# A change to a kernel

A Trainium2 kernel in raw Bass. Each change is traced through the code before it is run; then its result is given, and at the end why.

## The inputs

From the reference program:

~~~python
D_MODEL = 1024
BATCH = 1
SEQ = 256
DEPTH = 2
GRID_W = 64
CTX_LEN = 256
N_MIXERS = 2
N_ATTN_LAYERS = (DEPTH + 1) // 2
N_LRU_LAYERS = DEPTH // 2
HEAD_DIM = 64
N_HEADS = 16
N_KV_HEADS = 4
GROUP = N_HEADS // N_KV_HEADS
WINDOW = 128
ATTN_BLOCK = 128
ROPE_THETA = 10000.0
D_RNN = 1280
LRU_BLOCKS = 16
LRU_BLOCK_W = D_RNN // LRU_BLOCKS
CONV_W = 4
CONV_LEFT = 2
LRU_C = 8.0
N_EXPERTS = 64
TOP_K = 8
N_GROUPS = 8
TOPK_GROUPS = 4
D_EXPERT = 256
ROUTED_SCALE = 2.5
MOE_BLOCK = 128
RMS_EPS = 1e-6
kernel_name = 'hybrid_swa_sink_rglru_moe_dit'
~~~

The reference program's inputs, by name, type and shape:

~~~text
x: float32 [1, 256, 1024]
c: float32 [1, 1024]
ctx: float32 [1, 256, 1024]
c_ctx: float32 [1024]
ada_w: float32 [2, 1024, 6144]
ada_b: float32 [2, 6144]
norm1_g: float32 [2, 1024]
norm2_g: float32 [2, 1024]
attn_w_qkv: float32 [1, 1024, 1536]
attn_w_o: float32 [1, 1024, 1024]
attn_sink: float32 [1, 16]
lru_w_in: float32 [1, 1024, 2560]
lru_conv_w: float32 [1, 4, 1280]
lru_conv_b: float32 [1, 1280]
lru_wa: float32 [1, 2, 16, 80, 80]
lru_ba: float32 [1, 2, 1280]
lru_wx: float32 [1, 2, 16, 80, 80]
lru_bx: float32 [1, 2, 1280]
lru_lam: float32 [1, 2, 1280]
lru_w_out: float32 [1, 1280, 1024]
moe_router_w: float32 [2, 1024, 64]
moe_router_bias: float32 [2, 64]
moe_w_gate: float32 [2, 64, 1024, 256]
moe_w_up: float32 [2, 64, 1024, 256]
moe_w_down: float32 [2, 64, 256, 1024]
shared_w_gate: float32 [2, 1024, 256]
shared_w_up: float32 [2, 1024, 256]
shared_w_down: float32 [2, 256, 1024]
final_g: float32 [1024]
~~~

## The kernel

This version passes the check below. Parts that the changes do not touch are left out, as marked.

~~~python
import math
import concourse.bass as bass
from concourse import mybir
from contextlib import ExitStack
F32 = mybir.dt.float32
BF16 = mybir.dt.bfloat16
F32R = mybir.dt.float32r
I32 = mybir.dt.int32
U32 = mybir.dt.uint32
ALU = mybir.AluOpType
ACT = mybir.ActivationFunctionType
AX = mybir.AxisListType
P = 128
D = 1024
KD = D // P
SEQ = 256
CTX = 256
TOK = SEQ + CTX
LAT_TILES = SEQ // P
TILES = TOK // P
NMOD = 6
SH1, SC1, GATE1, SH2, SC2, GATE2 = range(NMOD)
# ... lines 23 to 26 left out
KV = 4
GROUP = HEADS // KV
HD = 64
QD = HEADS * HD
# ... lines 31 to 33 left out
SCALE = HD ** -0.5
NEG = -1e30
RNN = 1280
RB = 16
RW = RNN // RB
NB = RNN // P
HT = P // 2
def gate_tiles():
    tiles = []
    for j in range(RNN // HT):
        first, last = HT * j // RW * RW, (HT * j + HT - 1) // RW * RW + RW - 1
        tiles += [(j, k) for k in range(first // P, last // P + 1)]
    return tiles
GATE_TILES = gate_tiles()
# ... lines 48 to 73 left out
FIELD = {}
# ... lines 75 to 80 left out
    def __init__(self, eng, sem):
        self.eng, self.sem, self.n = eng, sem, 0
# ... lines 83 to 88 left out
class Core:
    def __init__(self, nc, stack, ins, table, out):
        self.nc, self.stack, self.ins, self.out = nc, stack, ins, out
        self.table_dram = table
        self.mod_rows = nc.dram_tensor("mod_rows", (2, 2, NMOD * D), F32, kind="Internal").ap()
        self.h2_rows = nc.dram_tensor("h2_rows", (TOK, D), F32, kind="Internal").ap()
        self.y_rows = nc.dram_tensor("y_rows", (TOK * TOPK, D), F32, kind="Internal").ap()
        self.mod_layer = 0
        self.sems = []
    def sem(self, name):
        self.sems.append(self.nc.alloc_semaphore(name=name))
        return self.sems[-1]
# ... lines 101 to 106 left out
    def mod_slots(self, first, n):
        return self.mods[:, first:first + n, :] if first < 8 else self.mods_rest[:, first - 8:first - 8 + n, :]
    def mod(self, t, m):
        return self.mod_slots(MOD_SLOT[self.mod_layer][t // LAT_TILES][m], 1)[:, 0, :]
    def mod_source(self, layer, stream, a, b):
        rows = self.mod_rows[layer, stream, a * D:b * D]
        return rows.partition_broadcast(P).rearrange("p (m d) -> p m d", d=D)
# ... lines 114 to 116 left out
class AdaGroups:
    W = 2 * D
    TILES = 4
    def __init__(self, g, tag, groups, bank, w, row, gains):
        self.g, self.groups, self.bank, self.bufs = g, groups, bank, len(w)
        self.count = len(groups) * KD
        self.w, self.row, self.gains = w, row, gains
        bufs = self.bufs
        self.w_in = [g.sem(f"{tag}_w_in{i}") for i in range(bufs)]
        self.small, self.used, self.added = g.sem(tag + "_small"), g.sem(tag + "_used"), g.sem(tag + "_added")
        self.ready, self.stored = g.sem(tag + "_ready"), g.sem(tag + "_stored")
    def scaled(self, n):
        part = self.groups[n][1]
# ... lines 130 to 132 left out
    def load_small(self, q):
        ins = self.g.ins
        for n, (layer, part) in enumerate(self.groups):
            for j in range(self.TILES):
                c0 = part * self.W + j * 512
# ... lines 138 to 143 left out
    def load(self, q, m):
        n, k = divmod(m, KD)
        layer, part = self.groups[n]
        if m >= self.bufs:
            q.wait_ge(self.used, m - self.bufs + 1)
        src = self.g.ins["ada_w"][layer].rearrange("(p k) n -> p k n", k=KD)[:, k, part * self.W:(part + 1) * self.W]
        q.dma_start(self.w[m % self.bufs], src).then_inc(self.w_in[m % self.bufs], 16)
    def project(self, pe, m):
        n, k = divmod(m, KD)
        if k == 0 and n:
            pe.wait_ge(self.added, n)
        pe.wait_ge(self.w_in[m % self.bufs], 16 * (m // self.bufs + 1))
        for j in range(self.TILES):
            last = pe.matmul(self.g.ps[32 * j:32 * j + 32, self.bank, :], self.g.cs[:, k, :], self.w[m % self.bufs][:, j * 512:(j + 1) * 512],
                             start=(k == 0), stop=(k == KD - 1))
        last.then_inc(self.used, 1)
    def finish(self, dve, n):
        dve.wait_ge(self.small, 16 * self.smalls())
        dve.wait_ge(self.used, KD * (n + 1))
        dve.tensor_tensor(self.row[:, n, :], self.g.ps[:, self.bank, :], self.row[:, n, :], ALU.add).then_inc(self.added, 1)
        dve.wait_ge(self.added, n + 1)
        if self.scaled(n):
            r = self.scaled(n)[0]
            dve.scalar_tensor_tensor(self.row[r, n, :], self.row[r, n, :], 1.0, self.gains[r, :], ALU.add, ALU.mult).then_inc(self.ready, 1)
        else:
            dve.sem_inc(self.ready, 1)
    def store(self, q, n):
        layer, part = self.groups[n]
        q.wait_ge(self.ready, n + 1)
        for s in range(2):
            for j in range(self.TILES):
                c0 = part * self.W + j * 512
                q.dma_start(self.g.mod_rows[layer, s:s + 1, c0:c0 + 512], self.row[32 * j + s:32 * j + s + 1, n, :]).then_inc(self.stored, 16)
    def wait_stored(self, q, n):
        q.wait_ge(self.stored, 16 * 2 * self.TILES * (n + 1))
def ada_phase(g):
    nc, ins = g.nc, g.ins
    with ExitStack() as st:
        sb = lambda n, s, d=F32: st.enter_context(nc.sbuf_tensor(n, s, d))
# ... lines 183 to 186 left out
        mod_in, x_in, consts = g.sem("mod_in0"), g.sem("x_in"), g.sem("consts")
        norm = NormRows(g, "n1", lambda t: g.mod(t, SH1), lambda t: g.mod(t, SC1))
        with nc.Block() as block:
            @block.sync
            def _(sp):
# ... lines 192 to 197 left out
                for stream in range(2):
                    sp.dma_start(g.mod_slots(2 * stream, 2), g.mod_source(0, stream, SH1, SC1 + 1)).then_inc(mod_in, 16)
# ... lines 200 to 206 left out
            def _(act):
# ... lines 208 to 213 left out
                for t in range(TILES):
                    norm.act(act, t)
            @block.tensor
            def _(pe):
                pe.wait_ge(c_silu, 2)
                for m in range(ada.count):
                    ada.project(pe, m)
            @block.vector
            def _(dve):
# ... lines 223 to 227 left out
                dve.tensor_copy(g.ident_bf[:], g.ident)
                dve.tensor_copy(g.mask_bf[:], g.field("mask"))
                dve.tensor_copy(g.before_bf[:], g.field("before"))
                ada.finish(dve, 0)
# ... lines 232 to 238 stand in the diff
        self.g, self.shift, self.gain = g, shift, gain
        self.squared, self.rooted = g.sem(tag + "_squared"), g.sem(tag + "_rooted")
        self.steps, self.ready = g.sem(tag + "_steps"), g.sem(tag + "_ready")
    def act(self, act, t):
        g = self.g
        act.activation(g.junk[:], g.x[:, t, :], ACT.Square, accum_out=g.sumsq[:, t:t + 1]).then_inc(self.squared, 1)
        act.wait_ge(self.squared, t + 1)
        act.activation(g.root[:, t:t + 1], g.sumsq[:, t:t + 1], ACT.Sqrt, bias=g.eps[:, 0:1], scale=1.0 / D).then_inc(self.rooted, 1)
    def dve(self, dve, t):
        g, h = self.g, self.g.h[:, t, :]
# ... lines 249 to 254 stand in the diff
            return
        rows.then_inc(self.steps, 1)
        dve.wait_ge(self.steps, 2 * t + 2)
        dve.tensor_tensor(h, h, self.shift(t), ALU.add).then_inc(self.ready, 1)
def qkv_phase(g, qT, kT, v):
    nc, ins = g.nc, g.ins
    PAIRS = HEADS // 2
    CH = 256
    NCH = QKV // CH
    HALF_Q = QD // 2
    with ExitStack() as st:
        sb = lambda n, s, d=F32: st.enter_context(nc.sbuf_tensor(n, s, d))
        h_hi = sb("n1_h_hi", [P, KD, TOK], F32R)
        h_lo = sb("n1_h_lo", [P, KD, TOK], F32R)
        w_hi = sb("qkv_w_hi", [P, 2, KD, CH], F32R)
        w_lo = sb("qkv_w_lo", [P, 2, KD, CH], F32R)
        w = qT[:].rearrange("p m c -> p (m c)").rearrange("p (q k c) -> p q k c", q=2, c=CH)
        qk = sb("qk", [P, TILES, QD + KVD])
        rot = g.h[:, 0, 0:CH]
        wide = lambda a: a.rearrange("p m d -> p (m d)")
        ada = AdaGroups(g, "ada1", [(0, 1), (0, 2)], 5, [wide(g.mods[:, 0:2, :]), wide(g.mods[:, 2:4, :]), wide(g.h[:, 2:4, :])],
                        g.h[:, 1, :].rearrange("p (n c) -> p n c", c=512), g.h[:, 0, 512:1024])
        g.mod_in = g.sem("mod_in1")
        w_ready = [g.sem(f"qkv_w_ready{q}") for q in range(2)]
# ... lines 279 to 281 left out
        hturned, h_high, h_split, hi_s, lo_s = (g.sem("qkv_" + n) for n in ("hturned", "h_high", "h_split", "hi_s", "lo_s"))
        projected, chain_s, kz = g.sem("qkv_projected"), g.sem("qkv_chain"), g.sem("k_zeroed")
        evac_a, evac_v = g.sem("qkv_evac_act"), g.sem("qkv_evac_dve")
        turned, turned_a, turned_v = g.sem("qk_turned"), g.sem("qk_turned_act"), g.sem("qk_turned_dve")
        jobs = [(c, t) for c in range(NCH) for t in range(TILES)]
        BANKS = 3
# ... lines 288 to 292 left out
        chunks = [("q", m) for m in range(PAIRS)] + [("k", m) for m in range(KV // 2)]
        def evacuated(eng, n):
            eng.wait_ge(evac_v if on_dve(n) else evac_a, count(n, on_dve(n)))
        with nc.Block() as block:
            @block.sync
            def _(sp):
                src = ins["attn_w_qkv"][0].rearrange("(p k) n -> p k n", k=KD)
                for n, (c, k0, k1) in enumerate(parts):
                    if c >= 2:
                        sp.wait_ge(lo_s, part_of(c - 2) + 1 if c > 2 else WPARTS)
                    done = w_first[n] if c == 0 else w_ready[c % 2]
                    if c < NCH - 2:
                        half, a = divmod(c, 2)
                        for s in range(2):
                            c0 = half * HALF_Q + s * (HALF_Q // 2) + a * (CH // 2)
                            sp.dma_start(w[:, c % 2, k0:k1, s * (CH // 2):(s + 1) * (CH // 2)],
                                         src[:, k0:k1, c0:c0 + CH // 2]).then_inc(done, 16)
                    else:
                        sp.dma_start(w[:, c % 2, k0:k1, :], src[:, k0:k1, c * CH:(c + 1) * CH]).then_inc(done, 16)
# ... lines 312 to 322 left out
            def _(act):
                def rows_high(t):
                    act.wait_ge(hturned, t + 1)
                    for b in range(2):
                        act.activation(h_hi[:, 4 * b:4 * b + 4, t * P:(t + 1) * P],
                                       g.ps[:, b, :].rearrange("p (k c) -> p k c", c=P), ACT.Copy).then_inc(h_high, 1)
                def weights_high(n):
                    c, k0, k1 = parts[n]
                    if c == 0:
                        act.wait_ge(w_first[n], 32)
                    else:
                        act.wait_ge(w_ready[c % 2], chunk_loaded(c))
                    if c >= 2:
                        act.wait_ge(projected, TILES * (c - 1))
                    act.activation(w_hi[:, c % 2, k0:k1, :], w[:, c % 2, k0:k1, :], ACT.Copy).then_inc(hi_s, 1)
# ... lines 338 to 344 left out
                for n, (c, t) in enumerate(jobs):
                    if not on_dve(n):
                        act.wait_ge(projected, n + 1)
                        dst = v[:, t, :] if c == NCH - 1 else qk[:, t, c * CH:(c + 1) * CH]
# ... lines 349 to 356 left out
            def _(dve):
                chain = Chain(dve, chain_s)
                def rows_low(t):
                    for b in range(2):
                        dve.wait_ge(h_high, 2 * t + b + 1)
                        part = (slice(None), slice(4 * b, 4 * b + 4), slice(t * P, (t + 1) * P))
                        dve.tensor_tensor(h_lo[part], g.ps[:, b, :].rearrange("p (k c) -> p k c", c=P),
                                          h_hi[part].bitcast(F32), ALU.subtract).then_inc(h_split, 1)
                def weights_low(n):
                    c, k0, k1 = parts[n]
                    dve.wait_ge(hi_s, n + 1)
                    dve.tensor_tensor(w_lo[:, c % 2, k0:k1, :], w[:, c % 2, k0:k1, :],
                                      w_hi[:, c % 2, k0:k1, :].bitcast(F32), ALU.subtract).then_inc(lo_s, 1)
# ... lines 370 to 379 left out
                for n, (c, t) in enumerate(jobs):
# ... lines 381 to 385 left out
                    c0, s0 = (FIELD[f][0] + t * HD for f in ("rope_c", "rope_s"))
# ... lines 387 to 416 left out
            def _(pe):
# ... lines 418 to 447 left out
                for m, (kind, i) in enumerate(chunks):
                    if m >= 2:
                        pe.wait_ge(turned_a if m % 2 else turned_v, m // 2)
                    for t in range(TILES):
                        src = qk[:, t, (QD if kind == "k" else 0) + i * P:(QD if kind == "k" else 0) + (i + 1) * P]
                        last = pe.transpose(g.ps[:, 6 + m % 2, t * P:(t + 1) * P], src, g.ident)
                    last.then_inc(turned, 1)
def attention_phase(g, qT, kT, v, o):
    nc, ins = g.nc, g.ins
# ... lines 457 to 461 left out
    with ExitStack() as st:
        sb = lambda n, s, d=F32: st.enter_context(nc.sbuf_tensor(n, s, d))
# ... lines 464 to 472 left out
        turned, evac_a, evac_v, mixed = g.sem("prob_turned"), g.sem("probT_act"), g.sem("probT_dve"), g.sem("mixed")
        chain_s, o_evac, sink_arg, sink_exp = g.sem("att_chain"), g.sem("o_evac"), g.sem("sink_arg"), g.sem("sink_exp")
        HALF = HEADS // 2
        with nc.Block() as block:
# ... lines 477 to 522 left out
            def _(dve):
# ... lines 524 to 538 left out
                def copy(w):
                    dve.wait_ge(turned, w + 1)
# ... lines 541 to 543 left out
                    dve.tensor_copy(probT[:, w % 2, k0:TOK], g.ps[:, T_BANK + w % 2, k0:TOK]).then_inc(evac_v, 1)
# ... lines 545 to 558 left out
            def _(act):
                def copy(w):
                    act.wait_ge(turned, w + 1)
# ... lines 562 to 564 left out
                    act.activation(probT[:, w % 2, k0:TOK], g.ps[:, T_BANK + w % 2, k0:TOK], ACT.Copy).then_inc(evac_a, 1)
                def sink_terms(n):
                    t, hs = n // 2, slice(n % 2 * HALF, (n % 2 + 1) * HALF)
                    act.wait_ge(sink_arg, n + 1)
                    act.activation(sinkexp[:, t, hs], sinkexp[:, t, hs], ACT.Exp).then_inc(sink_exp, 1)
                for u in range(len(units) + AHEAD):
                    if u < len(units):
# ... lines 572 to 575 left out
                        if u >= S_BANKS:
                            act.wait_ge(turned, u - S_BANKS + 1)
                        act.activation(prob[:, u % S_BANKS, k0:TOK], g.ps[:, u % S_BANKS, k0:TOK], ACT.Exp,
                                       bias=nbias[:, t, hd:hd + 1], scale=SCALE, accum_out=rowsum[:, t, hd:hd + 1]).then_inc(exped, 1)
# ... lines 580 to 584 left out
def project_phase(g, tag, w_dram, kp, nk, tiles, srcT=None, src=None, spare=None):
    rows = kp if srcT is None else srcT.shape[0]
    nc = g.nc
    with ExitStack() as st:
        sb = lambda n, s, d=F32: st.enter_context(nc.sbuf_tensor(n, s, d))
        w = sb(tag + "_w", [rows, nk, D])
        if srcT is None:
# ... lines 592 to 598 stand in the diff
        hturned, hT_done = g.sem(tag + "_hturned"), g.sem(tag + "_hT_done")
        g.h_stored, g.h_stores = h_stored, tiles
        norm = NormRows(g, tag + "_n2", lambda t: g.mod(t, SH2), lambda t: g.mod(t, SC2))
        turned_a, turned_v = g.sem(tag + "_turned_act"), g.sem(tag + "_turned_dve")
        gated_s, added = g.sem(tag + "_gated_s"), g.sem(tag + "_added")
# ... lines 604 to 610 left out
        with nc.Block() as block:
# ... lines 612 to 615 left out
            def _(pool):
                if rows > kp:
                    pad(pool, 1)
                if ada:
                    ada.load_small(pool)
                    for m in range(ada.count):
                        ada.load(pool, m)
# ... lines 623 to 625 left out
            def _(sp):
                for i in range(nk // WG):
                    if rows > kp:
                        sp.wait_ge(padded[i % 2], i // 2 + 1)
                    sp.dma_start(w[0:kp, WG * i:WG * (i + 1), :], w_dram[:, WG * i:WG * (i + 1), :]).then_inc(w_ready[i], 16)
                for t in range(tiles):
                    sp.wait_ge(norm.ready, t + 1)
                    sp.dma_start(g.h2_rows[t * P:(t + 1) * P, :], g.h[:, t, :]).then_inc(h_stored, 16)
            @block.tensor
            def _(pe):
                def turn_rows(t):
                    pe.wait_ge(norm.ready, t + 1)
# ... lines 638 to 641 left out
                    last.then_inc(hturned, 1)
                if src is not None:
                    for t in range(tiles):
# ... lines 645 to 649 left out
                        last.then_inc(turned, 1)
                for t in range(tiles):
# ... lines 652 to 656 left out
                    for k in range(nk):
                        if t == 0 and k % WG == 0:
                            pe.wait_ge(w_ready[k // WG], 16)
# ... lines 660 to 717 left out
class Routes:
    def __init__(self, sb, layer, tiles):
        n = f"l{layer}_"
        self.slot = sb(n + "slot", [P, tiles, EXPERTS])
        self.entry = sb(n + "entry", [P, tiles, EXPERTS, 3 * PIECES], BF16)
        self.expert = sb(n + "expert", [1, NBMAX], I32)
        self.count = sb(n + "count", [1, 1], I32)
class UnitRoutes:
    def __init__(self, sb, tiles):
        self.slot = sb("l0_slot", [P, tiles, EXPERTS])
        self.entry = sb("l0_entry", [P, tiles, EXPERTS, 3 * PIECES], BF16)
        self.owner = sb("l0_owner", [1, 2, NU], I32)
        self.count = sb("l0_count", [1, 1], I32)
class UnitWeights:
    def __init__(self, g, sb, routes):
        self.routes = routes
        self.wgu = sb("m0_wgu", [P, 2, 2, 2, KD, FE])
        self.wd = g.mods[:].rearrange("p m d -> p (m d)").rearrange("p (q s j d) -> p q s j d", q=2, s=2, d=D)
        self.gate_in, self.up_in, self.down_in = ([g.sem(f"m0_{n}_in{i}") for i in range(3)] for n in ("gate", "up", "down"))
        self.gate_w, self.up_w = (g.ins[n][0].rearrange("e (p k) f -> e p k f", k=KD) for n in ("moe_w_gate", "moe_w_up"))
        self.down_w = g.ins["moe_w_down"][0].rearrange("e (p j) d -> e p j d", j=KF)
# ... lines 739 to 760 left out
    def __init__(self, g, sb, layer):
        ins, tag = g.ins, f"m{layer}_"
        self.wgu = sb(tag + "wgu", [P, 2, 2, 2, KD, FE])
        self.wd = sb(tag + "wd", [P, 2, KF, D])
        self.gate_in, self.up_in = ([g.sem(f"{tag}{n}_in{q}") for q in range(2)] for n in ("gate", "up"))
        self.down_in = g.sem(f"{tag}down_in")
        self.gate_w, self.up_w = (ins[n][layer].rearrange("e (p k) f -> e p k f", k=KD) for n in ("moe_w_gate", "moe_w_up"))
        self.down_w = ins["moe_w_down"][layer].rearrange("e (p j) d -> e p j d", j=KF)
# ... lines 769 to 784 left out
    nc, ins = g.nc, g.ins
    tag = f"r{layer}"
    E, S = EXPERTS, slots_of(tiles)
    full = tiles * P // S
    with ExitStack() as st:
        sb = lambda n, s, d=F32: st.enter_context(nc.sbuf_tensor(f"{tag}_{n}", s, d))
        sem = lambda n: g.sem(f"{tag}_{n}")
# ... lines 792 to 822 left out
        turned, hidT_s, y_done, gated_s = sem("hid_turned"), sem("hidT_s"), sem("y_done"), sem("gated_s")
# ... lines 824 to 918 left out
                tok0 = g.field("tok")[:, 0:1, None].to_broadcast([P, tiles, E])
# ... lines 920 to 1001 left out
    nc, ins = g.nc, g.ins
    layer, tag = 0, "r0"
# ... lines 1004 to 1007 left out
        sb = lambda n, s, d=F32: st.enter_context(nc.sbuf_tensor(f"{tag}_{n}", s, d))
        sem = lambda n: g.sem(f"{tag}_{n}")
# ... lines 1010 to 1048 left out
        turned, hidT_s, y_done, gated_s = sem("hid_turned"), sem("hidT_s"), sem("y_done"), sem("gated_s")
# ... lines 1050 to 1154 left out
                tok0 = g.field("tok")[:, 0:1, None].to_broadcast([P, tiles, E])
# ... lines 1156 to 1160 left out
                dve.tensor_scalar(number[:], g.field("tok", E)[:, 0:1], 1.0, None, ALU.add).then_inc(number_s, 1)
# ... lines 1162 to 1285 left out
def unit_phase(g, tiles, routes, weights):
# ... lines 1287 to 1290 left out
    with ExitStack() as st:
        sb = lambda n, s, d=F32: st.enter_context(nc.sbuf_tensor(f"{tag}_{n}", s, d))
        sem = lambda n: g.sem(f"{tag}_{n}")
# ... lines 1294 to 1303 left out
        zeroed, issue = sem("zeroed"), sem("issue")
# ... lines 1305 to 1309 left out
        GU, YB, XB, HT, MB = 0, 1, 3, 5, 6
# ... lines 1311 to 1417 left out
                def project(bufs, a, loaded, count, done):
                    pe.wait_ge(loaded, count)
                    pe.sem_inc(issue, 1)
                    for k in range(KD):
                        for s in range(2):
                            last = pe.matmul(g.ps[half[s], GU, a * FE:(a + 1) * FE], xT[:, k, half[s]], wgu[:, bufs[s][0], bufs[s][1], a, k, :],
                                             start=(k == 0), stop=(k == KD - 1))
                    last.then_inc(done, 1)
# ... lines 1426 to 1521 left out
def expert_pair_phase(g, layer, tiles, routes, weights, total):
    nc = g.nc
    tag = f"m{layer}"
    S = slots_of(tiles)
    last_token = tiles * P - 1
    half = (slice(0, S), slice(S, 2 * S))
    with ExitStack() as st:
        sb = lambda n, s, d=F32: st.enter_context(nc.sbuf_tensor(f"{tag}_{n}", s, d))
        sem = lambda n: g.sem(f"{tag}_{n}")
# ... lines 1531 to 1544 left out
        gathered, zeroed, issue = sem("gathered"), sem("zeroed"), sem("issue")
# ... lines 1546 to 1550 left out
        put_done, added, far_s = sem("put_done"), sem("added"), sem("far_s")
# ... lines 1552 to 1560 left out
        with nc.Block() as block:
# ... lines 1562 to 1611 left out
            def _(pe):
# ... lines 1613 to 1643 left out
                def project(q, r, a, loaded, done, inside=None):
                    pe.wait_ge(loaded[q], 32 * r + 32)
                    pe.sem_inc(issue, 1)
                    for k in range(KD):
                        if k == KD // 2 and inside:
                            inside()
                        for s in range(2):
                            last = pe.matmul(g.ps[half[s], GU, a * FE:(a + 1) * FE], xT[:, k, half[s]], wgu[:, q, s, a, k, :],
                                             start=(k == 0), stop=(k == KD - 1))
                    last.then_inc(done, 1)
# ... lines 1654 to 1695 left out
            def _(act):
# ... lines 1697 to 1699 left out
                def step(i):
# ... lines 1701 to 1708 left out
                    act.activation(y_hi[:], g.ps[:, YB:YB + 2, :].rearrange("p a b -> p (a b)"), ACT.Copy).then_inc(y_high, 1)
# ... lines 1710 to 1716 left out
            def _(dve):
# ... lines 1718 to 1741 left out
                def add(i, n):
                    t, half_of_d = jobs[n]
                    part = total[:, t, half_of_d * 512:(half_of_d + 1) * 512]
                    dve.wait_ge(put_done, J * i + n + 1)
                    dve.tensor_tensor(part, part, g.ps[:, TB, :], ALU.add).then_inc(added, 1)
                def step(i):
# ... lines 1748 to 1764 left out
                    dve.tensor_tensor(y_lo[:], g.ps[:, YB:YB + 2, :].rearrange("p a b -> p (a b)"), y_hi[:].bitcast(F32), ALU.subtract).then_inc(y_low, 1)
# ... lines 1766 to 1773 left out
                dve.memset(total, 0.0).then_inc(added, 1)
                tokens(0)
                turns = rounds(dve)
                step(0)
                with dve.Fori(0, turns) as m:
                    step(2 * m + 1)
# ... lines 1780 to 1785 stand in the diff
    H = D // 2
    KH = TOPK // 2
    jobs = [(t, part) for t in range(tiles) for part in range(2)]
    with ExitStack() as st:
        sb = lambda n, s, d=F32: st.enter_context(nc.sbuf_tensor(f"{tag}_{n}", s, d))
        rows = sb("rows", [P, 4, KH, D])
        total = sb("total", [P, 2, D])
        rows_in = [g.sem(f"{tag}_rows_in{q}") for q in range(4)]
# ... lines 1794 to 1826 stand in the diff
                    pe.wait_ge(rows_in[2 * (t % 2)], 16 * (t // 2 + 1))
                    if t >= 2:
                        pe.wait_ge(merged, t - 1)
                    for k in range(KH):
                        for n in range(2):
                            last = pe.matmul(g.ps[:, 2 * (t % 2) + n, :], g.ident, rows[:, 2 * (t % 2), k, n * H:(n + 1) * H],
# ... lines 1833 to 1835 left out
            def _(act):
                for t in range(tiles):
                    act.wait_ge(added, t + 1)
                    norm.act(act, t)
            @block.vector
            def _(dve):
                for t in range(tiles):
# ... lines 1843 to 1849 left out
                    dve.tensor_tensor(sums, g.ps[:, 2 * (t % 2):2 * (t % 2) + 2, :].rearrange("p a b -> p (a b)"), sums, ALU.add).then_inc(merged, 1)
                    dve.wait_ge(merged, t + 1)
                    dve.tensor_tensor(sums, sums, gate2[t], ALU.mult).then_inc(scaled, 1)
# ... lines 1853 to 1859 stand in the diff
    nc = g.nc
    with ExitStack() as st:
        gain = st.enter_context(nc.sbuf_tensor("fin_gain", [P, D], F32))
        gain_in, stored = g.sem("fin_gain_in"), g.sem("fin_stored")
        scaled, added = g.sem("fin_scaled"), g.sem("fin_added")
        norm = NormRows(g, "nf", None, lambda t: gain[:])
        with nc.Block() as block:
            @block.sync
            def _(sp):
                sp.dma_start(gain[:], g.ins["final_g"].partition_broadcast(P)).then_inc(gain_in, 16)
                for t in range(tiles):
                    sp.wait_ge(norm.ready, t + 1)
                    sp.dma_start(g.out[0, t * P:(t + 1) * P, :], g.h[:, t, :]).then_inc(stored, 16)
                sp.wait_ge(stored, 16 * tiles)
            @block.scalar
            def _(act):
                for t in range(tiles):
                    act.wait_ge(added, t + 1)
                    norm.act(act, t)
            @block.vector
            def _(dve):
                for t in range(tiles):
                    dve.tensor_tensor(total[:, t, :], total[:, t, :], g.mod(t, GATE2), ALU.mult).then_inc(scaled, 1)
                    dve.wait_ge(scaled, t + 1)
                    dve.tensor_tensor(g.x[:, t, :], g.x[:, t, :], total[:, t, :], ALU.add).then_inc(added, 1)
                dve.wait_ge(gain_in, 16)
                for t in range(tiles):
                    norm.dve(dve, t)
BA, BX, LAM, CW, CB = 0, 2, 4, 6, 10
# ... lines 1889 to 1895 stand in the diff
    chunks = len(outs) * P // CH
    per_chunk = CH // P
    with ExitStack() as st:
        sb = lambda n, s, d=F32: st.enter_context(nc.sbuf_tensor(n, s, d))
        h_hi = sb("n3_h_hi", [P, KD, TOK], F32R)
        h_lo = sb("n3_h_lo", [P, KD, TOK], F32R)
# ... lines 1902 to 1916 stand in the diff
                    r0, r1 = max(RW * n, P * k), min(RW * n + RW, P * k + P)
                    c0, c1 = max(RW * n, HT * j), min(RW * n + RW, HT * j + HT)
                    if r0 < r1:
                        q.dma_start(dst[r0 - P * k:r1 - P * k, :, s, c0 - HT * j:c1 - HT * j],
                                    ins[name][0, :, n, r0 - RW * n:r1 - RW * n, c0 - RW * n:c1 - RW * n].rearrange("d c f -> c d f")).then_inc(landed, 16)
        pieces = sum(max(RW * n, P * k) < min(RW * n + RW, P * k + P) for j, k in GATE_TILES
                     for n in range(HT * j // RW, (HT * j + HT - 1) // RW + 1))
# ... lines 1924 to 1938 stand in the diff
                for i, name in enumerate(("lru_ba", "lru_bx", "lru_lam")):
                    pool.dma_start(praw[2 * NB * i:2 * NB * (i + 1), :], ins[name][0].rearrange("d (n c) -> (d n) c", c=P)).then_inc(par_in, 16)
# ... lines 1941 to 1947 stand in the diff
                gate_weights(pool, wx, "lru_wx", wx_in)
                pool.wait_ge(wx_in, 16 * pieces)
            @block.tensor
# ... lines 1951 to 1991 stand in the diff
                    ps = g.ps[:, n % BANKS, 0:TOK if main else SEQ]
                    if main:
                        q = i % 2
# ... lines 1995 to 1999 left out
                        act.activation(upad[:, q, :, LEFT:LEFT + SEQ], ps.rearrange("p (s c) -> p s c", s=2), ACT.Copy).then_inc(evac, 1)
                        act.wait_ge(evac, n + 1)
                        act.activation(uc[:, i, :].rearrange("p (s c) -> p s c", s=2), upad[:, q, :, 0:SEQ], ACT.Identity,
                                       bias=col(CB, i), scale=col(CW, i)).then_inc(tap0, 1)
                    else:
                        act.activation(gate[:, i, :], ps, ACT.Gelu_apprx_tanh).then_inc(evac, 1)
                    if n + SPLIT < len(outs):
                        weights_high(n + SPLIT)
# ... lines 2008 to 2028 stand in the diff
                for n, (main, i) in enumerate(outs):
                    if main:
                        q = i % 2
                        dve.wait_ge(tap0, i + 1)
                        u = uc[:, i, :].rearrange("p (s c) -> p s c", s=2)
                        for j in range(1, TAPS):
                            tap = dve.scalar_tensor_tensor(u, upad[:, q, :, j:j + SEQ], col(CW + j, i), u, ALU.mult, ALU.add)
# ... lines 2036 to 2038 left out
                    if n + LOW < len(outs):
                        weights_low(n + LOW)
def lru_scan_phase(g, par, uc, gate, hsum, wa, wx):
    nc, ins = g.nc, g.ins
# ... lines 2043 to 2049 left out
    with ExitStack() as st:
        sb = lambda n, s, d=F32: st.enter_context(nc.sbuf_tensor("ls_" + n, s, d))
        sem = lambda n: g.sem("ls_" + n)
# ... lines 2053 to 2055 left out
        r = g.mods[:].rearrange("p m d -> p (m d)").rearrange("p (n c) -> p n c", c=TOK)[:, 0:SLOTS, :]
        bu = sb("bu", [P, SLOTS, TOK])
        a = sb("a", [P, SLOTS, TOK])
# ... lines 2059 to 2069 left out
        with nc.Block() as block:
# ... lines 2071 to 2095 left out
            def _(act):
                act.activation(z[:], lam, ACT.Abs).then_inc(acts, 1)
                act.wait_ge(acts, 1)
                act.activation(z[:], z[:], ACT.Exp, scale=-1.0).then_inc(zs, 1)
# ... lines 2100 to 2197 left out
def backbone(nc, ins, table, out):
    with ExitStack() as stack:
        g = Core(nc, stack, ins, table, out)
        sb = lambda n, s, d=F32: stack.enter_context(nc.sbuf_tensor(n, s, d))
        g.table = sb("table", [P, TABLE_W])
        g.x = sb("x_stream", [P, TILES, D])
        g.ident_bf, g.before_bf, g.ones_bf = (sb(n, [P, P], BF16) for n in ("ident_bf", "before_bf", "ones_bf"))
        g.mask_bf = sb("mask_bf", [P, LAT_TILES * SEQ], BF16)
        g.ones = sb("ones", [P, P])
        g.eps = sb("eps", [P, 1])
        g.ps = stack.enter_context(nc.psum_tensor("ps", [P, 8, 512], F32))
        g.cs = sb("c_silu", [P, KD, 32])
        g.ident = g.field("ident")
        g.h = sb("h", [P, TILES, D])
# ... lines 2212 to 2217 stand in the diff
            turned = ExitStack()
            with ExitStack() as att:
                sb = lambda n, s, d=F32: att.enter_context(nc.sbuf_tensor(n, s, d))
                qT = sb("qT", [P, HEADS // 2, TOK])
                kT = sb("kT", [P, KV // 2, 2, TOK])
# ... lines 2223 to 2226 left out
                g.turned_rows(turned, "hT0", TILES)
                project_phase(g, "ao", ins["attn_w_o"][0].rearrange("(p k) n -> p k n", k=KD), P, KD, TILES, src=o, spare=(qT, kT, v))
            with ExitStack() as moe:
# ... lines 2230 to 2233 left out
                turned.close()
# ... lines 2235 to 2237 left out
        with ExitStack() as layer:
            turned = ExitStack()
            with ExitStack() as lru:
                sb = lambda n, s, d=F32: lru.enter_context(nc.sbuf_tensor(n, s, d))
                hsum = sb("hsum", [P, NB, SEQ])
                with ExitStack() as inner:
                    sb = lambda n, s, d=F32: inner.enter_context(nc.sbuf_tensor(n, s, d))
                    par = sb("par", [P, 11 * NB])
                    uc = sb("uc", [P, NB, TOK])
                    gate = sb("gate", [P, NB, SEQ])
                    wa, wx = (sb(n, [P, 2, len(GATE_TILES), HT]) for n in ("gates_wa", "gates_wx"))
# ... lines 2249 to 2264 left out
def shape_table():
# ... lines 2266 to 2285 left out
    for layer, tiles in enumerate((TILES, LAT_TILES)):
# ... lines 2287 to 2290 left out
    nf = HD // 4
    inv = np.exp(f(-math.log(ROPE_THETA)) * np.arange(nf, dtype=f) / f(nf)).astype(f)
    tok = np.arange(SEQ)
# ... lines 2294 to 2301 left out
def kernel(**inputs):
# ... lines 2303 to 2307 left out
    arrays, ins = {}, {}
    for name in _INS:
        a = _np.ascontiguousarray(inputs[name])
        arrays[f"in_{name}"] = a
        ins[name] = nc.dram_tensor(f"in_{name}", a.shape, _mybir.dt.from_np(a.dtype), kind="ExternalInput").ap()
    arrays["in_table"] = shape_table()
    table = nc.dram_tensor("in_table", arrays["in_table"].shape, F32, kind="ExternalInput").ap()
# ... lines 2315 to 2318 left out
~~~

## The check

Each version is built for the chip and then run in the instruction-level simulator with its race detector on. The run must end, and the outputs must be finite and agree with the reference within bounds. A version can fail by a data race, a semaphore race, a deadlock, NaN or inf, wrong values, a read of memory that it has not written, or a refusal by the build. The simulator fills memory that was never written with NaN and refuses most reads of bytes that still belong to an earlier tile. The race detector takes semaphore waits and drains, with what follows from them, as order. Queue order serves between TensorE's matmuls and transposes, except in the row-tile case below; on another engine it does not order a compute instruction's write after an earlier compute instruction's read, whatever the distance. It also counts as data races, when nothing orders them, two engines on one PSUM bank and 32-partition quadrant, reads included; two matmuls from different row tiles of one tiling mode into one bank and quadrant; and two Pool instructions in which different Q7 cores both read or both write the same 16 partitions, the cores being counted from each operand's start partition. A wait on an engine's compute instruction covers its earlier compute instructions. Most reads of SBUF or PSUM bytes last written under another tensor's name are refused, padding included.

## Change 1, to the kernel above

~~~diff
--- before.py
+++ after.py
@@ -232,7 +232,7 @@
                 dve.wait_ge(mod_in, 32)
                 for t in range(TILES):
                     norm.dve(dve, t)
-MOD_LOADS1 = [(0, 0, 0, 2), (6, 1, 0, 2), (2, 0, 2, 6)]
+MOD_LOADS1 = [(2, 0, 2, 6)]
 MOD_SLOT = [([0, 1, 4, 5, 8, 9], [2, 3, 6, 7, 10, 11]), ([0, 1, 2, 3, 4, 5], [6, 7])]
 class NormRows:
     def __init__(self, g, tag, shift, gain):
@@ -249,6 +249,9 @@
         dve.wait_ge(self.rooted, t + 1)
         dve.reciprocal(g.rstd[:, t:t + 1], g.root[:, t:t + 1]).then_inc(self.steps, 1)
         dve.wait_ge(self.steps, 2 * t + 1 if self.shift else t + 1)
+        if self.gain is None:
+            dve.tensor_scalar(h, g.x[:, t, :], g.rstd[:, t:t + 1], None, ALU.mult).then_inc(self.ready, 1)
+            return
         rows = dve.scalar_tensor_tensor(h, g.x[:, t, :], g.rstd[:, t:t + 1], self.gain(t), ALU.mult, ALU.mult)
         if self.shift is None:
             rows.then_inc(self.ready, 1)
@@ -592,7 +595,7 @@
             srcT = sb(tag + "_srcT", [P, KD, tiles * P])
         gated = src[:, 0:2, :] if src is not None else sb(tag + "_gated", [P, 2, D])
         WG = 2
-        late_mods = MOD_LOADS1[2:] if g.mod_layer else []
+        late_mods = MOD_LOADS1 if g.mod_layer else []
         mod_in = g.sem(tag + "_mod_in")
         w_ready = [g.sem(f"{tag}_w_ready{i}") for i in range(nk // WG)]
         turned, done, h_stored = g.sem(tag + "_turned"), g.sem(tag + "_done"), g.sem(tag + "_h_stored")
@@ -1780,6 +1783,16 @@
                     step(2 * m + 2)
                 for n in range(J):
                     add(2 * turns, n)
+class LruWeights:
+    CH = 2 * P
+    RAW = 4
+    def __init__(self, g):
+        self.src = g.ins["lru_w_in"][0].rearrange("(p k) n -> p k n", k=KD)
+        self.w = g.mods[:].rearrange("p m d -> p (m d)").rearrange("p (q k c) -> p q k c", q=self.RAW, c=self.CH)
+        self.ready = [g.sem(f"li_w_ready{q}") for q in range(self.RAW)]
+    def load(self, sp, c):
+        c0 = (RNN + c * self.CH) % (2 * RNN)
+        sp.dma_start(self.w[:, c % self.RAW, :, :], self.src[:, :, c0:c0 + self.CH]).then_inc(self.ready[c % self.RAW], 16)
 def combine_phase(g, layer, tiles):
     nc = g.nc
     tag = f"c{layer}"
@@ -1794,33 +1807,23 @@
         summed, pe_summed, scaled = g.sem(f"{tag}_summed"), g.sem(f"{tag}_pe_summed"), g.sem(f"{tag}_scaled")
         halved, merged = g.sem(f"{tag}_halved"), g.sem(f"{tag}_merged")
         src = g.y_rows[0:tiles * P * TOPK, :].rearrange("(t p k) d -> t p k d", p=P, k=TOPK)
-        added, mod_in, stored = g.sem(f"{tag}_added"), g.sem(f"{tag}_mod_in"), g.sem(f"{tag}_stored")
+        added = g.sem(f"{tag}_added")
+        g.lru_in = LruWeights(g)
         gate2 = [g.mod(t, GATE2) for t in range(tiles)]
-        if layer == 0:
-            g.mod_layer = 1
-            norm = NormRows(g, "n3", lambda t: g.mod(t, SH1), lambda t: g.mod(t, SC1))
-        else:
-            gain = sb("gain", [P, D])
-            norm = NormRows(g, "nf", None, lambda t: gain[:])
+        g.mod_layer = 1
+        norm = NormRows(g, "n3", None, None)
+        g.mcol_in = g.sem("n3_mcol_in")
         with nc.Block() as block:
             @block.sync
             def _(sp):
-                def load_mods():
-                    for dst, stream, a, b in MOD_LOADS1[0:2]:
-                        sp.dma_start(g.mod_slots(dst, b - a), g.mod_source(1, stream, a, b)).then_inc(mod_in, 16)
+                for stream in range(2):
+                    sp.dma_start(g.mcol[:, stream, :, :], g.mod_rows[1, stream, 0:2 * D].rearrange("(m p k) -> p m k", p=P, k=KD)).then_inc(g.mcol_in, 16)
                 for n, (t, part) in enumerate(jobs):
                     if n >= 4:
                         sp.wait_ge(pe_summed if part == 0 else summed, t - 1)
                     sp.dma_start(rows[:, n % 4, :, :], src[t][:, part * KH:(part + 1) * KH, :]).then_inc(rows_in[n % 4], 16)
-                    if n == 1 and layer == 0:
-                        load_mods()
-                    if n == 1 and layer == 1:
-                        sp.dma_start(gain[:], g.ins["final_g"].partition_broadcast(P)).then_inc(mod_in, 16)
-                if layer == 1:
-                    for t in range(tiles):
-                        sp.wait_ge(norm.ready, t + 1)
-                        sp.dma_start(g.out[0, t * P:(t + 1) * P, :], g.h[:, t, :]).then_inc(stored, 16)
-                    sp.wait_ge(stored, 16 * tiles)
+                for c in range(LruWeights.RAW):
+                    g.lru_in.load(sp, c)
             @block.tensor
             def _(pe):
                 for t in range(tiles):
@@ -1853,7 +1856,6 @@
                     dve.wait_ge(scaled, t + 1)
                     dve.tensor_tensor(g.x[:, t, :], g.x[:, t, :], sums, ALU.add).then_inc(added, 1)
                     if t:
-                        dve.wait_ge(mod_in, 32 if layer == 0 else 16)
                         norm.dve(dve, t - 1)
                 norm.dve(dve, tiles - 1)
 def finish_phase(g, tiles, total):
@@ -1889,7 +1891,7 @@
 def lru_in_phase(g, par, uc, gate, hsum, wa, wx):
     nc, ins = g.nc, g.ins
     CH = 2 * P
-    RAW, SPLIT, LOW, BANKS = 4, 3, 2, 4
+    RAW, SPLIT, LOW, BANKS = LruWeights.RAW, 3, 2, 4
     PAD = SEQ + TAPS - 1
     PAR = 96 + 14
     outs = [(True, n) for n in range(NB)] + [(False, n) for n in range(NB)]
@@ -1902,15 +1904,21 @@
         w_hi = sb("lru_w_hi", [P, SPLIT, KD, P], F32R)
         w_lo = sb("lru_w_lo", [P, LOW, KD, P], F32R)
         praw = sb("lru_praw", [PAR, P])
-        w = g.mods[:].rearrange("p m d -> p (m d)").rearrange("p (q k c) -> p q k c", q=RAW, c=CH)
+        w, w_ready = g.lru_in.w, g.lru_in.ready
+        hm = g.h[:].rearrange("p t d -> p (t d)").rearrange("p (k c) -> p k c", k=KD)
+        mod_a, mod_v = g.sem("li_mod_act"), g.sem("li_mod_dve")
         upad = hsum[:].rearrange("p n c -> p (n c)")[:, 0:4 * PAD].rearrange("p (q s c) -> p q s c", q=2, s=2)
-        w_ready = [g.sem(f"li_w_ready{q}") for q in range(RAW)]
         hturned, h_high, h_split, hi_s, lo_s = (g.sem("li_" + n) for n in ("hturned", "h_high", "h_split", "hi_s", "lo_s"))
         par_in, par_turned, par_s = g.sem("li_par_in"), g.sem("li_par_turned"), g.sem("li_par_s")
         done, evac, padz, chain_s = g.sem("li_done"), g.sem("li_evac"), g.sem("li_padz"), g.sem("li_chain")
         conv, tap0, zeroed, wa_in, wx_in = (g.sem("li_" + n) for n in ("conv", "tap0", "zeroed", "wa_in", "wx_in"))
         col = lambda s, n: par[:, s * NB + n:s * NB + n + 1]
         raw = lambda n: w[:, n // per_chunk % RAW, :, n % per_chunk * P:(n % per_chunk + 1) * P]
+        def turned(s, k):
+            return g.ps[:, 4 * s + k // 2, k % 2 * SEQ:(k % 2 + 1) * SEQ]
+        def mod_rows_of(s, k):
+            return hm[:, k, s * SEQ:(s + 1) * SEQ]
+        ACT_FIRST = [0, 4, 1, 5, 2, 6, 3, 7]
         def gate_weights(q, dst, name, landed):
             for s, (j, k) in enumerate(GATE_TILES):
                 for n in range(HT * j // RW, (HT * j + HT - 1) // RW + 1):
@@ -1924,15 +1932,11 @@
         with nc.Block() as block:
             @block.sync
             def _(sp):
-                src = ins["lru_w_in"][0].rearrange("(p k) n -> p k n", k=KD)
-                for c in range(chunks):
-                    if c >= RAW:
-                        sp.wait_ge(lo_s, per_chunk * (c - RAW + 1))
-                    c0 = (RNN + c * CH) % (2 * RNN)
-                    sp.dma_start(w[:, c % RAW, :, :], src[:, :, c0:c0 + CH]).then_inc(w_ready[c % RAW], 16)
-                    if c == RAW - 1:
-                        sp.wait_ge(zeroed, 1)
-                        gate_weights(sp, wa, "lru_wa", wa_in)
+                sp.wait_ge(zeroed, 1)
+                gate_weights(sp, wa, "lru_wa", wa_in)
+                for c in range(RAW, chunks):
+                    sp.wait_ge(lo_s, per_chunk * (c - RAW + 1))
+                    g.lru_in.load(sp, c)
                 sp.wait_ge(wa_in, 16 * pieces)
             @block.gpsimd
             def _(pool):
@@ -1941,7 +1945,7 @@
                 pool.dma_start(praw[CW * NB:(CW + TAPS) * NB, :], ins["lru_conv_w"][0].rearrange("j (n c) -> (j n) c", c=P)).then_inc(par_in, 16)
                 pool.dma_start(praw[CB * NB:(CB + 1) * NB, :], ins["lru_conv_b"][0].rearrange("(n c) -> n c", c=P)).then_inc(par_in, 16)
                 pool.memset(upad, 0.0).then_inc(padz, 1)
-                pool.wait_ge(h_split, 2 * TILES)
+                pool.wait_ge(h_split, 2 * KD)
                 pool.memset(wa[:], 0.0).then_inc(zeroed, 1)
                 pool.memset(wx[:], 0.0).then_inc(zeroed, 1)
                 pool.wait_ge(zeroed, 2)
@@ -1951,41 +1955,54 @@
             def _(pe):
                 for t in range(TILES):
                     for k in range(KD):
-                        last = pe.transpose(g.ps[:, 2 * t + k // 4, (k % 4) * P:(k % 4 + 1) * P], g.h[:, t, k::KD], g.ident)
+                        last = pe.transpose(turned(t // 2, k)[:, t % 2 * P:(t % 2 + 1) * P], g.h[:, t, k::KD], g.ident)
                     last.then_inc(hturned, 1)
-                pe.wait_ge(h_split, 2 * TILES)
+                def project(n, tok):
+                    pe.wait_ge(lo_s, n + 1)
+                    for k in range(KD):
+                        for m, (wp, h) in enumerate(((w_hi, h_hi), (w_hi, h_lo), (w_lo, h_hi))):
+                            last = pe.matmul(g.ps[:, n % BANKS, tok], wp[:, n % (LOW if m == 2 else SPLIT), k, :], h[:, k, tok],
+                                             start=(k == 0 and m == 0), stop=(k == KD - 1 and m == 2))
+                    return last
+                for s in range(2):
+                    pe.wait_ge(h_split, KD * (s + 1))
+                    for n in range(LOW):
+                        last = project(n, slice(s * SEQ, (s + 1) * SEQ))
+                        if s == 1:
+                            last.then_inc(done, 1)
                 for n, (main, i) in enumerate(outs):
-                    width = TOK if main else SEQ
-                    pe.wait_ge(lo_s, n + 1)
                     if n >= BANKS:
                         pe.wait_ge(evac, n - BANKS + 1)
-                    for k in range(KD):
-                        for m, (wp, h) in enumerate(((w_hi, h_hi), (w_hi, h_lo), (w_lo, h_hi))):
-                            last = pe.matmul(g.ps[:, n % BANKS, 0:width], wp[:, n % (LOW if m == 2 else SPLIT), k, :], h[:, k, 0:width],
-                                             start=(k == 0 and m == 0), stop=(k == KD - 1 and m == 2))
-                    last.then_inc(done, 1)
+                    if n >= LOW:
+                        project(n, slice(0, TOK if main else SEQ)).then_inc(done, 1)
                     if n == 0:
                         pe.wait_ge(par_in, 80)
                         pe.transpose(g.ps[:, 7, 0:PAR], praw[:], g.ident[0:PAR, 0:PAR]).then_inc(par_turned, 1)
             @block.scalar
             def _(act):
-                def rows_high(t):
-                    act.wait_ge(hturned, t + 1)
-                    for b in range(2):
-                        act.activation(h_hi[:, 4 * b:4 * b + 4, t * P:(t + 1) * P],
-                                       g.ps[:, 2 * t + b, :].rearrange("p (k c) -> p k c", c=P), ACT.Copy).then_inc(h_high, 1)
+                def rows_high(s):
+                    act.wait_ge(hturned, 2 * s + 2)
+                    for k in range(KD):
+                        if k // 4 == 1:
+                            act.activation(mod_rows_of(s, k), turned(s, k), ACT.Identity,
+                                           bias=g.mcol[:, s, 0, k:k + 1], scale=g.mcol[:, s, 1, k:k + 1]).then_inc(mod_a, 1)
+                    for k in ACT_FIRST:
+                        if k // 4 == 1:
+                            act.wait_ge(mod_a, 4 * s + k - 3)
+                        else:
+                            act.wait_ge(mod_v, 4 * s + k + 1)
+                        act.activation(h_hi[:, k, s * SEQ:(s + 1) * SEQ], mod_rows_of(s, k), ACT.Copy).then_inc(h_high, 1)
                 def weights_high(n):
                     c = n // per_chunk
                     act.wait_ge(w_ready[c % RAW], 16 * (c // RAW + 1))
                     if n >= SPLIT:
                         act.wait_ge(done, n - SPLIT + 1)
                     act.activation(w_hi[:, n % SPLIT, :, :], raw(n), ACT.Copy).then_inc(hi_s, 1)
+                weights_high(0)
+                act.wait_ge(g.mcol_in, 32)
                 rows_high(0)
+                weights_high(1)
                 rows_high(1)
-                weights_high(0)
-                rows_high(2)
-                rows_high(3)
-                weights_high(1)
                 weights_high(2)
                 for n, (main, i) in enumerate(outs):
                     act.wait_ge(done, n + 1)
@@ -2008,21 +2025,26 @@
             @block.vector
             def _(dve):
                 chain = Chain(dve, chain_s)
-                def rows_low(t):
-                    for b in range(2):
-                        dve.wait_ge(h_high, 2 * t + b + 1)
-                        part = (slice(None), slice(4 * b, 4 * b + 4), slice(t * P, (t + 1) * P))
-                        dve.tensor_tensor(h_lo[part], g.ps[:, 2 * t + b, :].rearrange("p (k c) -> p k c", c=P),
-                                          h_hi[part].bitcast(F32), ALU.subtract).then_inc(h_split, 1)
+                def rows_low(s):
+                    dve.wait_ge(hturned, 2 * s + 2)
+                    for k in range(4):
+                        dve.tensor_scalar(mod_rows_of(s, k), turned(s, k),
+                                          g.mcol[:, s, 1, k:k + 1], g.mcol[:, s, 0, k:k + 1], ALU.mult, ALU.add).then_inc(mod_v, 1)
+                    for n, k in enumerate(ACT_FIRST):
+                        dve.wait_ge(h_high, KD * s + n + 1)
+                        part = (slice(None), k, slice(s * SEQ, (s + 1) * SEQ))
+                        dve.tensor_tensor(h_lo[part], mod_rows_of(s, k), h_hi[part].bitcast(F32), ALU.subtract).then_inc(h_split, 1)
                 def weights_low(n):
                     dve.wait_ge(hi_s, n + 1)
                     if n >= LOW:
                         dve.wait_ge(done, n - LOW + 1)
                     dve.tensor_tensor(w_lo[:, n % LOW, :, :], raw(n), w_hi[:, n % SPLIT, :, :].bitcast(F32), ALU.subtract).then_inc(lo_s, 1)
-                for t in range(TILES):
-                    rows_low(t)
-                for n in range(LOW):
-                    weights_low(n)
+                dve.wait_ge(g.mcol_in, 32)
+                weights_low(0)
+                for s in range(2):
+                    rows_low(s)
+                    if s == 0:
+                        weights_low(1)
                 dve.wait_ge(par_turned, 1)
                 dve.tensor_copy(par[:], g.ps[:, 7, 0:PAR]).then_inc(par_s, 1)
                 dve.wait_ge(par_s, 1)
@@ -2212,6 +2234,7 @@
         g.junk = sb("squares", [P, D], BF16)
         g.sumsq, g.root, g.rstd = (sb(n, [P, TILES]) for n in ("sumsq", "root", "rstd"))
         g.mods = sb("mods", [P, 8, D])
+        g.mcol = sb("n3_mcol", [P, 2, 2, KD])
         with ExitStack() as layer:
             g.mods_rest = layer.enter_context(nc.sbuf_tensor("mods_rest", [P, 4, D], F32))
             ada_phase(g)
~~~

### Trace

1. Hunks, in order.
 - `MOD_LOADS1` keeps only the slot 2 to 5 load.
 - `NormRows.dve` gains a branch for `gain is None`: one `tensor_scalar` into `g.h[:, t, :]`.
 - `project_phase`: `late_mods` takes the whole list.
 - New `LruWeights`: a view of `g.mods` and the four semaphores `li_w_ready`.
 - `combine_phase`: the final-norm branch and `mod_in` go; `g.mcol` is loaded; four weight chunks are prefetched into `g.mods`.
 - `combine_phase` DVE: the `mod_in` wait goes.
 - `lru_in_phase`: `RAW` comes from the class; `w`, `hm` (over `g.h`), `mod_a`, `mod_v` and `turned` are set up.
 - SP: chunks 0 to 3 are no longer loaded here. Pool: waits `h_split` at 16.
 - PE, ACT, DVE: modulation after the transpose, and the first two projections split by stream.
 - `backbone`: `g.mcol`, [128, 2, 2, 8] F32, 128 bytes per partition.

2. `MOD_LOADS1`. The old `MOD_LOADS1[2:]` was `[(2, 0, 2, 6)]`, which is now the whole list. The slots for layer 1, `[0, 1, 2, 3, 4, 5]`, put GATE1 to GATE2 at 2 to 5. SH1 and SC1 had only `n3` as printed reader, and `n3` now takes no slots. This closes.

3. `NormRows.dve` with `gain` and `shift` None. For t = 0, `reciprocal` raises `steps` to 1 and the wait is `t + 1` = 1; for t = 3 both are 4. The `tensor_scalar(h, x, rstd, None, ALU.mult)` call has one [P, 1] fp32 scalar, which the Trainium skill (VectorE: DVE Perf Modes) allows. `ready` rises once per tile. The branch returns before the shift add. It closes.

4. Does the prefetch into `g.mods` overwrite something that is still read in combine? The view is 4 * 8 * 256 = 8192 floats, exactly 8 * 1024. `gate2` is taken before `g.mod_layer = 1`, so it uses slots 10 and 11; `mod_slots` sends first >= 8 to `mods_rest`. The norm reads no slots. `wd` in `UnitWeights` used `g.mods` in an earlier block. No printed reader remains in this block.

5. `g.mcol`. The source `"(m p k) -> p m k"` gives element m * 1024 + 8p + k. The transpose reads `g.h[:, t, k::KD]`, so partition p of result k is column 8p + k. They match. m = 0 is the shift and m = 1 the gain; ACT uses `bias=...0`, `scale=...1`, and DVE multiplies by 1 and then adds 0. Two DMAs of 16 make 32, and both consumers wait for 32. It closes. The stores of the layer 1 `mod_rows` shift and gain read here lie in earlier phases, and the removed loads read the same rows in this phase without a wait of their own.

6. PSUM in `lru_in_phase`. `turned(s, k)` is bank 4s + k // 2, columns 256 * (k % 2). Stream 0 takes banks 0 to 3, stream 1 banks 4 to 7. DVE reads k = 0 to 3 (banks 4s, 4s + 1) and ACT k = 4 to 7 (banks 4s + 2, 4s + 3), so they never meet. PE writes banks 4 to 7 for t = 2, 3 while banks 0 to 3 are read. No conflict.

7. Split projections. For s = 0, `h_split` >= 8 means that all eight stream 0 rows were modulated, so banks 0 and 1 were already read. PE writes columns 0:256 of banks 0 and 1. For s = 1 the start flag in bank 0 clears the bits of the whole bank, but the Trainium skill (PSUM) says only bits are cleared, not data, and the first group is complete by then. `done` rises once per n, in the s = 1 pass. The `praw` transpose into bank 7 follows `h_split` >= 16, after all stream 1 reads. This closes.

8. Deadlock check. ACT: `weights_high(0)`, stream 0 rows, `weights_high(1)`, stream 1 rows. DVE: `weights_low(0)` needs `hi_s` 1; the stream 0 rows raise `mod_v` to 4, then wait `h_high` 1 to 8; `weights_low(1)` needs `hi_s` 2. ACT waits `mod_v >= 4 * s + k + 1`: 1 to 4, then 5 to 8; `mod_a >= 4 * s + k - 3`: 1 to 4, then 5 to 8. PE `project(1)` needs `lo_s` 2, which arrives after the stream 0 rows. SP waits `zeroed`, which needs `h_split` 16 and no chunk past 3. No cycle.

9. Now the new memory, `hm`. `g.h` is [128, 4, 1024], so flattened 4096 columns; with k = 8, c = 512. So `hm[:, k]` is flat columns 512k to 512k + 511: k = 0, 1 in tile 0; k = 2, 3 in tile 1; k = 4, 5 in tile 2; k = 6, 7 in tile 3. Are all tiles transposed before the first modulated rows overwrite them? For s = 0, DVE writes k = 0 to 3, in tiles 0 and 1, after `dve.wait_ge(hturned, 2 * s + 2)` = 2. `last.then_inc(hturned, 1)` stands in the t loop, so 2 means that t = 0 and t = 1 are done. Those writes are ordered.

10. ACT at s = 0: `act.wait_ge(hturned, 2 * s + 2)` is also 2. It then runs `act.activation(mod_rows_of(s, k), turned(s, k), ACT.Identity, ...)` for k = 4 to 7. For k = 4 the destination is flat columns 2048 to 2303, which is `g.h[:, 2, 0:256]`. PE reads `g.h[:, 2, k::KD]` at t = 2 for k = 0 to 7; each read takes every eighth column of tile 2, hence 32 of those 256. For k = 6 the destination is `g.h[:, 3, 0:256]`, read at t = 3.

11. Does another wait order the two? Before this write ACT waits only for `w_ready[0]`, `mcol_in` and `hturned` >= 2. `hturned` reaches 3 only after t = 2 and 4 after t = 3; ACT asks for 4 first in `rows_high(1)`. PE between t = 1 and t = 2 waits for nothing. So the write by ACT and the read by PE are unordered, on every schedule. The Trainium skill (architecture overview) says that engines run in parallel and synchronize only through semaphores. The read may also pick up modulated stream 0 rows in place of tile 2, so values could be spoiled as well.

12. Remaining places, briefly. Stream 1 writes of both engines follow `hturned` 4 and go to columns 256 to 511 of each k, so they are ordered. DVE reads ACT's rows through `h_high`, which ACT raises after waiting on `mod_a`. The SP reloads wait on `lo_s`. Nothing else opens.

13. Weighing. The arithmetic, banks, counts and semaphore order hold. The single fault is ACT's stream 0 modulation of k = 4 to 7, which overwrites tiles 2 and 3 of `g.h` with only tiles 0 and 1 known to be transposed. It does not depend on timing for the detector, and nothing printed fails before it. The forecast is a data race between ACT and PE on `g.h`.

Verdict before the run: it fails with a data race (chance of passing: 3 in 100).

### Result

The version failed with a data race.

~~~text
RaceCondition: Single-core race (core 0)
WRITE(h) without proper synchronization with prior op READ(h) which is PE instruction #4271, but this WRITE is only synchronized with PE instructions through #4270.
Prior Instruction I-6477 :  PE Matmult out=[dt.float32@ps_set+2048:[[4096, 128], [1, 128]]] in=[dt.float32@table_set:[[1781, 128], [1, 128]], dt.float32@h_set+2048:[[4096, 128], [8, 128]]] start_tensor_calc=True stop_tensor_calc=True is_transpose=True tile_size=(128, 128) tile_position=(0, 0) 
Current Instruction I-7069 : ACT Activation wait:S[li_hturned]>=2 out=[dt.float32@h_set+2048:[[4096, 128], [1, 256]]] in=[dt.float32@ps_set+1024:[[4096, 128], [1, 256]], dt.float32@n3_mcol_set+4:[[32, 128], [1, 1]], dt.float32@n3_mcol_set+12:[[32, 128], [1, 1]], 0] func=ActivationFunctionType.Identity  update:S[li_mod_act]++1
~~~

## Trying a fix

Steps 9 to 11 found it. The WRITE(h) by ACT at `h_set+2048`, behind `S[li_hturned]>=2`, is the stream 0, k = 4 row; READ(h), PE #4271, is the first tile 2 transpose. A stream-major `hm` keeps each stream inside its own two tiles.

~~~diff
--- before.py
+++ after.py
@@ -1906,5 +1906,5 @@
         praw = sb("lru_praw", [PAR, P])
         w, w_ready = g.lru_in.w, g.lru_in.ready
-        hm = g.h[:].rearrange("p t d -> p (t d)").rearrange("p (k c) -> p k c", k=KD)
+        hm = g.h[:].rearrange("p t d -> p (t d)").rearrange("p (s k c) -> p s k c", s=2, k=KD)
         mod_a, mod_v = g.sem("li_mod_act"), g.sem("li_mod_dve")
         upad = hsum[:].rearrange("p n c -> p (n c)")[:, 0:4 * PAD].rearrange("p (q s c) -> p q s c", q=2, s=2)
@@ -1918,5 +1918,5 @@
             return g.ps[:, 4 * s + k // 2, k % 2 * SEQ:(k % 2 + 1) * SEQ]
         def mod_rows_of(s, k):
-            return hm[:, k, s * SEQ:(s + 1) * SEQ]
+            return hm[:, s, k, :]
         ACT_FIRST = [0, 4, 1, 5, 2, 6, 3, 7]
         def gate_weights(q, dst, name, landed):
~~~

Stream 0 now fills flat columns 0 to 2047, tiles 0 and 1, behind `hturned` 2; stream 1 fills tiles 2 and 3 behind `hturned` 4. The sixteen 256-column slices stay disjoint, every access goes through `mod_rows_of`, and no count, wait or allocation changes. The remaining risk is a fault that the race hid: the split accumulation groups in banks 0 and 1, the prefetch into `g.mods`, or a left-out line. Chance of passing: 88 in 100.

The patched version passed the check.

The pass bears out the stream-major `hm`. It accepts the split accumulation groups in banks 0 and 1 and the prefetch into `g.mods` only as part of the whole version, since no run tested them alone. The patched version was not run on a chip. The patch cures the overlap, adds no wait and gives up nothing of the change; `mod_rows_of` serves both engines, so no second place needs mending.

## Why change 1 failed

The deciding rule is the one in step 11, and the message reports its breach: the ACT write to `h` was ordered only behind PE instruction #4270, and the read of tile 2 is #4271. On a chip PE could therefore transpose overwritten rows; that was not run. Before the change no printed line of this phase wrote `g.h`: `rows_high` went from PSUM straight to `h_hi`.

The trace in hindsight. One detail is false: step 4 puts `gate2` in slots 10 and 11, but `MOD_SLOT[0]` gives `GATE2` slots 9 and 11. Both are at least 8, so they still lie in `mods_rest` and the step's conclusion stands. Steps 9 to 11 decided the case and hold.

The message bears out two side steps as well. The input `ps_set+1024` is bank 2, which is `turned(0, 4)`, and the PE output `ps_set+2048` is bank 4, as step 6 has it. The mcol offsets 4 and 12 agree with step 5.

Step 4's "No printed reader remains" and step 5's remark on the earlier `mod_rows` stores rest partly on left-out lines. The patched version keeps those lines, so the simulator accepts them. The wrong values that step 11 calls possible were not seen: the failing run ended with the race report.

To carry over. When a buffer still being read tile by tile is reused in place through a reshaped view, compute the flat range of each write and check that the waits ahead of it cover the pending reads of every tile in that range, not only of the tiles that supplied the data.
